# A change to a kernel

A Trainium2 kernel in Tile. Each change is traced through the code before it is run; then its result is given, and at the end why.

## The inputs

From the reference program:

~~~python
D_MODEL = 1024
BATCH = 1
SEQ = 1024
DEPTH = 2
DEC_BATCH = 8
DEC_SEQ = 1
PAST_LEN = 8192
PAGE_SIZE = 128
N_HYB_LAYERS = (DEPTH + 1) // 2
N_SSM_LAYERS = DEPTH // 2
CONV_WIDTH = 4
CHUNK = 64
NORM_EPS = 1e-6
GDN_HEADS = 4
GDN_KEY_DIM = 128
GDN_VAL_DIM = 128
GDN_QKV_DIM = GDN_HEADS * (2 * GDN_KEY_DIM + GDN_VAL_DIM)
GDN_OUT_DIM = GDN_HEADS * GDN_VAL_DIM
RET_HEADS = 4
RET_KEY_DIM = 64
RET_VAL_DIM = 128
RET_OUT_DIM = RET_HEADS * RET_VAL_DIM
ROPE_BASE = 10000.0
HYB_MIX_DIM = GDN_OUT_DIM + RET_OUT_DIM
HYB_IN_SIZES = (GDN_QKV_DIM, GDN_OUT_DIM, GDN_HEADS, GDN_HEADS,
                RET_HEADS * RET_KEY_DIM, RET_HEADS * RET_KEY_DIM, RET_OUT_DIM, RET_OUT_DIM)
HYB_IN_DIM = sum(HYB_IN_SIZES)
SSM_INNER = 2 * D_MODEL
SSM_HEAD_DIM = 64
SSM_HEADS = SSM_INNER // SSM_HEAD_DIM
SSM_GROUPS = 4
SSM_HEADS_PER_GROUP = SSM_HEADS // SSM_GROUPS
SSM_STATE = 128
SSM_CONV_DIM = SSM_INNER + 2 * SSM_GROUPS * SSM_STATE
SSM_IN_DIM = sum(SSM_IN_SIZES)
~~~

The reference program's inputs, by name, type and shape:

~~~text
x_prompt: float32 [1, 1024, 1024]
x_sample: float32 [8, 1, 1024]
state_gdn: float32 [1, 8, 4, 128, 128]
state_gdn_conv: float32 [1, 8, 3, 1536]
state_ret: float32 [1, 8, 4, 64, 128]
state_ssm: float32 [1, 8, 32, 128, 64]
state_ssm_conv: float32 [1, 8, 3, 3072]
norm_mix: float32 [2, 1024]
norm_mlp: float32 [2, 1024]
norm_final: float32 [1024]
w_in_hyb: float32 [1, 1024, 3592]
gdn_conv_w: float32 [1, 4, 1536]
gdn_a_log: float32 [1, 4]
gdn_dt_bias: float32 [1, 4]
gdn_norm_w: float32 [1, 128]
ret_norm_w: float32 [1, 512]
w_out_hyb: float32 [1, 1024, 1024]
w_in_ssm: float32 [1, 1024, 5152]
ssm_conv_w: float32 [1, 4, 3072]
ssm_conv_b: float32 [1, 3072]
ssm_dt_bias: float32 [1, 32]
ssm_a_log: float32 [1, 32]
ssm_d: float32 [1, 32]
ssm_norm_w: float32 [1, 2048]
w_out_ssm: float32 [1, 2048, 1024]
mlp_w1: float32 [2, 1024, 4096]
mlp_w2: float32 [2, 4096, 1024]
~~~

## The kernel

This version passes the check below. Parts that the changes do not touch are left out, as marked.

~~~python
import math
from contextlib import ExitStack
import numpy as np
import concourse.bass as bass
import concourse.tile as tile
from concourse import mybir
F32 = mybir.dt.float32
F32R = mybir.dt.float32r
BF16 = mybir.dt.bfloat16
AF = mybir.ActivationFunctionType
ALU = mybir.AluOpType
AX = mybir.AxisListType
PSUM = bass.MemoryType.PSUM
P = 128
T = 1032
SEQ = 1024
NDEC = 8
NW = 344
# ... lines 19 to 43 left out
HF = 15
# ... lines 45 to 47 left out
for _n, _w in (("perm", 128), ("rdt", 512), ("qdec", 256), ("kdec", 4), ("gend", 2), ("gcol", 2), ("gam", 4),
               ("hmask", 2), ("bmask", 16)):
# ... lines 50 to 52 left out
class Kern:
    def __init__(self, ctx, tc, I, O):
        self.ctx, self.tc, self.nc, self.I, self.O = ctx, tc, tc.nc, I, O
        nc = self.nc
        self.cp = ctx.enter_context(tc.tile_pool(name="cp", bufs=1))
        self.wp = ctx.enter_context(tc.tile_pool(name="wp", bufs=1))
        self.xp = ctx.enter_context(tc.tile_pool(name="xp", bufs=1))
        self.pp = ctx.enter_context(tc.tile_pool(name="pp", bufs=1, space=PSUM))
        c0 = self.cp.tile([P, 516], F32, name="c0")
        nc.sync.dma_start(c0, I["c0"])
        self.ident = c0[:, 0:128]
# ... lines 64 to 68 left out
        nc.sync.dma_start(self.vec, I["vec"])
# ... lines 70 to 75 left out
    def pg(self, n=NW):
        return self.pp.tile([P, 512], F32, tag="g", name="pg", bufs=3)
    def pm(self):
        return self.pp.tile([P, 512], F32, tag="m", name="pm", bufs=3)
    def load_w(self, src, n, normw=None, lo_eng=None):
        nc = self.nc
        raw = self.wp.tile([P, 512], F32, tag="raw", name="raw", bufs=3)
        nc.sync.dma_start(raw[:, :n], src)
        if normw is not None:
            r3 = raw[:, :n].rearrange("p (k c) -> p k c", k=4)
            nc.gpsimd.tensor_tensor(out=r3, in0=r3, in1=normw.unsqueeze(2).to_broadcast([P, 4, n // 4]), op=ALU.mult)
        hi = self.wp.tile([P, 512], F32R, tag="hl", name="whi", bufs=6)
        lo = self.wp.tile([P, 512], F32R, tag="hl", name="wlo", bufs=6)
# ... lines 89 to 96 left out
    def gemm_tile(self, src, M, normw, evict):
        pss = [self.pg() for n in range(3)]
        for kh in range(2):
            hi, lo = self.load_w(src[:, kh * 4 * M:(kh + 1) * 4 * M], 4 * M, None if normw is None else normw[:, kh * 4:kh * 4 + 4])
            for n in range(3):
                for k4 in range(4):
                    k = kh * 4 + k4
                    s = slice(k4 * M, (k4 + 1) * M)
                    self.mm3(pss[n][:M, :NW], hi[:, s], lo[:, s], self.xh[k][:, NSL[n]], self.xl[k][:, NSL[n]],
                             k == 0, k == KT - 1)
        for n in range(3):
            evict(n, pss[n][:M, :NW])
    def gemm_flush(self, src, ah, al, evict):
        for m in range(8):
            hi, lo = self.load_w(src[m], 512, None, self.nc.gpsimd)
            for n in range(3):
                ps = self.pg()
# ... lines 114 to 132 left out
    def rsqrt(self, out, src, tp, name):
# ... lines 134 to 136 left out
        while len(v.shape) < len(sh):
            v = v.unsqueeze(2)
# ... lines 139 to 160 left out
    def load_x(self):
        nc, tc = self.nc, self.tc
        with tc.tile_pool(name="lx", bufs=1) as tp:
            ssq = tp.tile([P, T], F32, name="ssq0")
            for m in range(KT):
                xr = tp.tile([P, T], F32, tag="xr", name="xr", bufs=4)
                nc.sync.dma_start(xr, self.I["xT"][:, m, :])
# ... lines 168 to 170 left out
    def softplus(self, out, x, tp, tag, bufs=None):
# ... lines 172 to 209 left out
    def layer(self, l):
        tc = self.tc
        nk = 16 if l else 8
        with ExitStack() as es:
# ... lines 214 to 217 left out
            with tc.tile_pool(name=f"mix{l}", bufs=1, reuse_waits="tile") as gp:
# ... lines 219 to 228 left out
        raw = tp.tile([P, T], F32, tag="mraw", name="mraw", bufs=2)
# ... lines 230 to 236 left out
    def hyb_mixers(self, gp):
        nc, tc, I, O = self.nc, self.tc, self.I, self.O
        st = self.gdn_setup(gp)
        self.ret_setup(gp, st)
        wi = iter(range(28))
        def proj(dst, off=0):
            normw = self.V("mix0", 0, 8)
            def ev(n, ps):
                nc.vector.tensor_tensor(out=dst[:, off + n * NW:off + (n + 1) * NW], in0=ps, in1=self.rstd_bc[:, NSL[n]], op=ALU.mult)
            self.gemm_tile(I["wih"][next(wi)], 128, normw, ev)
        def gate(k):
            z = gp.tile([P, T], F32, tag="z", name="z", bufs=3)
            proj(z)
            self.silu2(z, 0.5, gp)
            nc.gpsimd.tensor_scalar(out=st["dz"][:, k, :], in0=z[:, SEQ:T], scalar1=1.0, scalar2=None, op0=ALU.mult)
            return z
        def head(h):
            feat = {}
            for i, kind in enumerate("qkv"):
                ti = i * 4 + h
                xc = gp.tile([P, 3 + T], F32, tag="xc", name="xc", bufs=2)
                nc.gpsimd.memset(xc[:, 0:3], 0.0)
                proj(xc, 3)
                nc.gpsimd.tensor_scalar(out=st["gco"][:, ti, :], in0=xc[:, 3 + 1021:3 + 1032], scalar1=1.0, scalar2=None, op0=ALU.mult)
                f = gp.tile([P, T], F32, tag="f", name="f" + kind, bufs=4)
                self.conv_silu(f, xc, st["gst"][:, ti], lambda i, ti=ti: st["cwh"][:, ti * 4 + i:ti * 4 + i + 1], None, gp)
                nc.gpsimd.tensor_scalar(out=st["dqkv"][:, i, h, :], in0=f[:, SEQ:T], scalar1=1.0, scalar2=None, op0=ALU.mult)
                feat[kind] = f
            feat["z"] = gate(h)
            self.gdn_head(gp, h, feat, st)
            nc.gpsimd.dma_start(self.spill[h], feat["z"][:, 0:SEQ])
        def ret(t):
            rr = []
            for i in range(2):
                f = gp.tile([P, T], F32, tag="f", name="rf", bufs=4)
                normw = self.V("mix0", 0, 8)
                raw = gp.tile([P, 3 + T], F32, tag="xc", name="xr", bufs=2)
                proj(raw)
# ... lines 275 to 281 stand in the diff
                    nc.gpsimd.tensor_tensor(out=f[:, NSL[n]], in0=raw[:, NSL[n]], in1=cs[:, 0, :], op=ALU.mult)
                    nc.vector.tensor_tensor(out=f[:, NSL[n]], in0=f[:, NSL[n]], in1=b, op=ALU.add)
                nc.gpsimd.tensor_scalar(out=st["drqk"][:, i, t, :], in0=f[:, SEQ:T], scalar1=1.0, scalar2=None, op0=ALU.mult)
                rr.append(f)
            vv = []
            for j in range(2):
                f = gp.tile([P, T], F32, tag="f", name="rv", bufs=4)
                proj(f)
# ... lines 290 to 295 stand in the diff
        head(0)
        head(1)
# ... lines 298 to 308 stand in the diff
        nc.sync.dma_start(c1f, I["c1"])
        c1 = gp.tile([P, 7 * 128], BF16, name="c1")
        nc.vector.tensor_copy(c1, c1f)
        mask = {b: c1[:, i * 128:(i + 1) * 128] for i, b in enumerate([1] + MASK_STEPS)}
        gst = gp.tile([P, 12, 3, NDEC], F32, name="gst")
        nc.sync.dma_start(gst, I["gconv"])
        gco = gp.tile([P, 12, 11], F32, name="gco")
        cwh = gp.tile([P, 48], F32, name="cwh")
        nc.vector.tensor_scalar(out=cwh, in0=self.V("gcw", 0, 48), scalar1=0.5, scalar2=None, op0=ALU.mult)
        gnh = gp.tile([P, 5], F32, name="gnh")
        nc.vector.tensor_scalar(out=gnh, in0=self.V("gnw", 0, 5), scalar1=0.5, scalar2=None, op0=ALU.mult)
        dqkv = gp.tile([P, 3, 4, NDEC], F32, name="dqkv")
        dz = gp.tile([P, 8, NDEC], F32, name="dz")
        normw = self.V("mix0", 0, 8)
        ba = gp.tile([8, T], F32, tag="row", name="ba")
        self.gemm_tile(I["wba"], 8, normw, lambda n, ps: nc.vector.tensor_tensor(
            out=ba[:, NSL[n]], in0=ps, in1=self.rstd_bc[:8, NSL[n]], op=ALU.mult))
        bt = gp.tile([P, 9, 8], F32, name="bt")
        nc.gpsimd.memset(bt, 0.0)
        pt = self.pm()
        for c in range(9):
            w = 128 if c < 8 else 8
            nc.tensor.transpose(pt[:w, c * 8:c * 8 + 8], ba[:, c * 128:c * 128 + w], self.ident[:8, :8])
        nc.scalar.copy(bt[:, 0:8, :], pt[:, 0:64].rearrange("p (c k) -> p c k", c=8))
        nc.scalar.copy(bt[:8, 8, :], pt[:8, 64:72])
        beta = gp.tile([P, 9, 4], F32, name="beta")
        nc.scalar.activation(beta, bt[:, :, 0:4], AF.Tanh, scale=0.5)
        nc.vector.tensor_scalar(out=beta, in0=beta, scalar1=0.5, scalar2=0.5, op0=ALU.mult, op1=ALU.add)
        ga = gp.tile([P, 9, 4], F32, name="ga")
        nc.vector.tensor_tensor(out=ga, in0=bt[:, :, 4:8], in1=self.V("gdtb", 0, 4).unsqueeze(1).to_broadcast([P, 9, 4]), op=ALU.add)
# ... lines 339 to 342 left out
        nc.vector.scalar_tensor_tensor(out=g, in0=g, scalar=-1.0, in1=ea.unsqueeze(1).to_broadcast([P, 9, 4]), op0=ALU.mult, op1=ALU.mult)
# ... lines 344 to 374 left out
    def ps2(self):
        return self.pp.tile([P, 512], F32, tag="s", name="ps", bufs=2)
    def gdn_head(self, gp, h, feat, st):
        nc = self.nc
        v, a, g, t = nc.vector, nc.scalar, nc.gpsimd, nc.tensor
        ident = self.ident
        def half(name):
            return gp.tile([P, 4, 128], F32, tag="hf", name=name, bufs=HF)
        def pair(name):
            return gp.tile([P, 2, 128], F32, tag="xw", name=name, bufs=6)
        def bc(x, n=4):
            return x.unsqueeze(2).to_broadcast([P, n, 128])
        def b3(x, n=4):
            return x.unsqueeze(1).to_broadcast([P, n, 128])
        def v3(x):
            return x.rearrange("p (c k) -> p c k", k=128)
        B = []
        for bi in range(2):
# ... lines 393 to 395 left out
            for kind in "kqv":
# ... lines 397 to 399 left out
                if kind == "v":
                    V = half("V")
# ... lines 402 to 405 left out
                ss = gp.tile([P, 4], F32, tag="ss" + kind, name="ss" + kind, bufs=2)
                v.tensor_reduce(out=ss, in_=sq, axis=AX.X, op=ALU.add)
                v.tensor_scalar(out=ss, in0=ss, scalar1=EPS, scalar2=None, op0=ALU.add)
                rr = gp.tile([P, 4], F32, tag="rr" + kind, name="rr" + kind, bufs=2)
                self.rsqrt(rr, ss, gp, "rr")
# ... lines 411 to 416 left out
            for kind in "kq":
# ... lines 418 to 433 left out
            pk = self.pm()
            for j in range(4):
                t.matmul(pk[:, j * 128:(j + 1) * 128], lhsT=fT["k"][:, j, :], rhs=fT["k"][:, j, :], start=True, stop=True)
            for j in range(4):
                v.scalar_tensor_tensor(out=LT[:, j, :], in0=pk[:, j * 128:(j + 1) * 128], scalar=st["beta"][:, c0 + j, h:h + 1],
                                       in1=DT[:, j, :], op0=ALU.mult, op1=ALU.mult)
            pk = self.pm()
            for j in range(4):
                t.matmul(pk[:, j * 128:(j + 1) * 128], lhsT=fT["k"][:, j, :], rhs=fT["q"][:, j, :], start=True, stop=True)
            v.tensor_tensor(out=QD, in0=v3(pk), in1=DT, op=ALU.mult)
# ... lines 444 to 446 left out
            B.append(dict(V=V, Kd=Kd, kT=fT["k"], qT=fT["q"], LT=LT, QD=QD, XT=XT))
        units = [(B[bi], slice(2 * i, 2 * i + 2)) for bi in range(2) for i in range(2)]
        for b in MASK_STEPS:
            Xs, Ws = [], []
            for u, s in units:
# ... lines 452 to 456 left out
                Xs.append(X)
            for (u, s), X in zip(units, Xs):
# ... lines 459 to 463 left out
                Ws.append(W)
# ... lines 465 to 469 left out
        S = None
        for bi in range(2):
            u = B[bi]
# ... lines 473 to 475 left out
            for j in range(4):
# ... lines 477 to 480 left out
                if S is not None:
                    t.matmul(p1[:, 0:128], lhsT=u["kT"][:, j, :], rhs=S, start=True, stop=True)
                    t.matmul(p1[:, 128:256], lhsT=u["qT"][:, j, :], rhs=S, start=True, stop=True)
# ... lines 484 to 496 left out
                Sn = gp.tile([P, 128], F32, tag="S", name="S", bufs=3)
                if S is not None:
                    v.scalar_tensor_tensor(out=Sn, in0=S, scalar=col("egend"), in1=p3[:, 0:128], op0=ALU.mult, op1=ALU.add)
# ... lines 500 to 503 left out
                S = Sn
            sq = gp.tile([P, 4, 128], F32, tag="Y", name="sqy", bufs=3)
            a.activation(sq, Y, AF.Square)
            ss = gp.tile([P, 4], F32, tag="ssy", name="ssy", bufs=2)
            v.tensor_reduce(out=ss, in_=sq, axis=AX.X, op=ALU.add)
            v.tensor_scalar(out=ss, in0=ss, scalar1=1.0 / 128, scalar2=EPS, op0=ALU.mult, op1=ALU.add)
            rr = gp.tile([P, 4], F32, tag="rry", name="rry", bufs=2)
            self.rsqrt(rr, ss, gp, "rry")
# ... lines 512 to 517 left out
        nc.sync.dma_start(self.O["pgdn"][h], S)
    def gdn_decode(self, gp, st):
        nc = self.nc
        v, a, g, t = nc.vector, nc.scalar, nc.gpsimd, nc.tensor
        ident = self.ident
        dq, dz = st["dqkv"], st["dz"]
        def small(name, sh):
            return gp.tile(sh, F32, name=name)
        sq = small("dsq", [P, 2, 32])
        a.activation(sq, dq[:, 0:2].rearrange("p i h b -> p i (h b)"), AF.Square)
        ps = self.pm()
        t.matmul(ps[:64, 0:56], lhsT=sq.rearrange("p i k -> p (i k)"), rhs=self.ones[:, :56], start=True, stop=True)
        rs = small("drs", [64, 1])
        v.tensor_scalar(out=rs, in0=ps[:64, 0:1], scalar1=EPS, scalar2=None, op0=ALU.add)
        self.rsqrt(rs, rs, gp, "drs")
        v.tensor_scalar(out=rs[0:32], in0=rs[0:32], scalar1=128.0 ** -0.5, scalar2=None, op0=ALU.mult)
        ps = self.pm()
        t.matmul(ps[:, 0:64], lhsT=rs[:, 0:1].to_broadcast([64, P]), rhs=ident[:64, :64], start=True, stop=True)
        kq = small("dkq", [P, 32, 2])
        for i in range(2):
            v.tensor_tensor(out=kq[:, :, 1 - i], in0=ps[:, i * 32:i * 32 + 32], in1=dq[:, i].rearrange("p h b -> p (h b)"), op=ALU.mult)
        bg = small("dbg2", [8, 2, 4, 8])
        for i, src in enumerate((st["beta"], st["g"])):
            v.tensor_tensor(out=bg[:, i], in0=src[:8, 8, :].unsqueeze(2).to_broadcast([8, 4, 8]),
                            in1=ident[:8, :8].unsqueeze(1).to_broadcast([8, 4, 8]), op=ALU.mult)
        ps = self.pm()
        t.matmul(ps[:, 0:64], lhsT=self.ones[:8, :], rhs=bg.rearrange("p i h b -> p (i h b)"), start=True, stop=True)
        be = small("dbe", [P, 32])
        v.tensor_copy(be, ps[:, 0:32])
        eg = small("deg", [P, 32])
        a.activation(eg, ps[:, 32:64], AF.Exp)
        pr = small("dpr", [P, 32])
        v.tensor_tensor(out=pr, in0=kq[:, :, 0], in1=kq[:, :, 1], op=ALU.mult)
        pqk = self.pm()
# ... lines 552 to 563 stand in the diff
        v.tensor_tensor(out=d, in0=dq[:, 2].rearrange("p h b -> p (h b)"), in1=d, op=ALU.subtract)
        v.tensor_tensor(out=d, in0=d, in1=be, op=ALU.mult)
        y = small("dy", [P, 32])
        v.tensor_tensor(out=y, in0=pk3[:, :, 1], in1=eg, op=ALU.mult)
        y2 = small("dy2", [P, 32])
        v.tensor_tensor(out=y2, in0=pqk[:, 0:32], in1=d, op=ALU.mult)
        v.tensor_tensor(out=y, in0=y, in1=y2, op=ALU.add)
        pt = self.pm()
        t.transpose(pt[:32, 0:128], d, ident)
# ... lines 573 to 589 stand in the diff
        v, a, t = nc.vector, nc.scalar, nc.tensor
        n = f"dn{k0}"
        if centre:
            pm = self.pm()
            t.matmul(pm[:, 0:32], lhsT=self.ones, rhs=y, start=True, stop=True)
            mean = gp.tile([P, 32], F32, name=n + "m")
            v.tensor_scalar(out=mean, in0=pm[:, 0:32], scalar1=1.0 / 128, scalar2=None, op0=ALU.mult)
            v.tensor_tensor(out=y, in0=y, in1=mean, op=ALU.subtract)
        sq = gp.tile([P, 32], F32, name=n + "s")
        a.activation(sq, y, AF.Square)
        ps = self.pm()
        t.matmul(ps[:32, 0:56], lhsT=sq, rhs=self.ones[:, :56], start=True, stop=True)
        rs = gp.tile([32, 1], F32, name=n + "r")
        v.tensor_scalar(out=rs, in0=ps[:32, 0:1], scalar1=1.0 / 128, scalar2=EPS, op0=ALU.mult, op1=ALU.add)
        self.rsqrt(rs, rs, gp, "dn")
        ps = self.pm()
        t.matmul(ps[:, 0:32], lhsT=rs[:, 0:1].to_broadcast([32, P]), rhs=self.ident[:32, :32], start=True, stop=True)
        v.tensor_tensor(out=y, in0=y, in1=ps[:, 0:32], op=ALU.mult)
        for h in range(4):
            v.scalar_tensor_tensor(out=self.dmix[:, k0 + h, :], in0=y[:, h * 8:h * 8 + 8], scalar=wh[:, wcols[h]:wcols[h] + 1],
                                   in1=dz[:, k0 + h, :], op0=ALU.mult, op1=ALU.mult)
    def ret_setup(self, gp, st):
        nc = self.nc
        c2 = gp.tile([P, RC_N], F32, name="c2")
        nc.sync.dma_start(c2, self.I["c2"])
        for n, (o, w) in RC.items():
            st[n] = c2[:, o:o + w]
        st["drqk"] = gp.tile([P, 2, 2, NDEC], F32, name="drqk")
        st["drv"] = gp.tile([P, 4, NDEC], F32, name="drv")
    def ret_pair(self, gp, t2, qf, kf, vf, gg, st):
        nc = self.nc
        v, a, g, t = nc.vector, nc.scalar, nc.gpsimd, nc.tensor
        ident = self.ident
        def half(name):
            return gp.tile([P, 4, 128], F32, tag="hf", name=name, bufs=HF)
        def v3(x):
            return x.rearrange("p (c k) -> p c k", k=128)
        S = None
        for bi in range(2):
# ... lines 629 to 634 left out
            v.tensor_tensor(out=kd.rearrange("p c (h k) -> p c h k", h=2), in0=pt.rearrange("p (c h k) -> p c h k", c=4, h=2),
                            in1=st["kdec"][:, 2 * t2:2 * t2 + 2].unsqueeze(1).unsqueeze(3).to_broadcast([P, 4, 2, 64]), op=ALU.mult)
            V = []
            for j2 in range(2):
# ... lines 639 to 641 left out
                V.append(half("rV"))
                a.copy(V[j2], v3(pt))
            qd = half("rqd")
            g.tensor_tensor(out=qd, in0=qf[:, cols].rearrange("p (c k) -> p c k", c=4),
                            in1=st["qdec"][:, t2 * 128:t2 * 128 + 128].unsqueeze(1).to_broadcast([P, 4, 128]), op=ALU.mult)
            M = []
            for j2 in range(2):
# ... lines 649 to 653 left out
                k = 2 * t2 + j2
                M.append(half("rM"))
                v.tensor_tensor(out=M[j2], in0=v3(p1), in1=st["rdt"][:, k * 128:k * 128 + 128].unsqueeze(1).to_broadcast([P, 4, 128]), op=ALU.mult)
            p2 = [self.ps2() for j2 in range(2)]
            for j in range(4):
                for j2 in range(2):
                    r = slice(64 * j2, 64 * j2 + 64)
                    o = p2[j2][:, j * 128:j * 128 + 128]
                    t.matmul(o, lhsT=M[j2][:, j, :], rhs=V[j2][:, j, :], start=True, stop=S is None)
                    if S is not None:
                        t.matmul(o, lhsT=qd[r, j, :], rhs=S[r, :], start=False, stop=True)
# ... lines 665 to 668 left out
                Sn = gp.tile([P, 128], F32, tag="S", name="rS", bufs=3)
                if S is None:
                    v.tensor_copy(Sn, p3[:, 0:128])
                else:
                    v.scalar_tensor_tensor(out=Sn, in0=S, scalar=st["gend"][:, t2:t2 + 1], in1=p3[:, 0:128], op0=ALU.mult, op1=ALU.add)
                S = Sn
            for j2 in range(2):
                k = 2 * t2 + j2
# ... lines 677 to 681 left out
                v.tensor_tensor(out=y, in0=yp, in1=mean.unsqueeze(2).to_broadcast([P, 4, 128]), op=ALU.subtract)
                sq = half("rsq")
                a.activation(sq, y, AF.Square)
                ss = gp.tile([P, 4], F32, tag="ssy", name="rss", bufs=2)
                v.tensor_reduce(out=ss, in_=sq, axis=AX.X, op=ALU.add)
                v.tensor_scalar(out=ss, in0=ss, scalar1=1.0 / 128, scalar2=EPS, op0=ALU.mult, op1=ALU.add)
                rr = gp.tile([P, 4], F32, tag="rry", name="rry", bufs=2)
                self.rsqrt(rr, ss, gp, "rry")
                g.tensor_tensor(out=y, in0=y, in1=rr.unsqueeze(2).to_broadcast([P, 4, 128]), op=ALU.mult)
                pt = self.ps2()
                for j in range(4):
                    t.transpose(pt[:, j * 128:(j + 1) * 128], y[:, j, :], ident)
                z = gg[j2][:, cols]
                v.scalar_tensor_tensor(out=z, in0=pt, scalar=st["gnh"][:, 1 + k:2 + k], in1=z, op0=ALU.mult, op1=ALU.mult)
        nc.sync.dma_start(self.O["pret"][t2], S)
    def ret_decode(self, gp, st):
        nc = self.nc
        v, a, g, t = nc.vector, nc.scalar, nc.gpsimd, nc.tensor
        ident = self.ident
        def small(name, sh):
            return gp.tile(sh, F32, name=name)
        qm, km = small("rqm", [P, 2, 2, 8]), small("rkm", [P, 2, 2, 8])
        for i, dst in enumerate((qm, km)):
            v.tensor_tensor(out=dst, in0=st["drqk"][:, i].unsqueeze(2).to_broadcast([P, 2, 2, 8]),
                            in1=st["hmask"].unsqueeze(1).unsqueeze(3).to_broadcast([P, 2, 2, 8]), op=ALU.mult)
        v.tensor_scalar(out=km, in0=km, scalar1=0.125, scalar2=None, op0=ALU.mult)
        pr = small("rpr", [P, 32])
        v.tensor_tensor(out=pr, in0=qm.rearrange("p t h b -> p (t h b)"), in1=km.rearrange("p t h b -> p (t h b)"), op=ALU.mult)
        pqk = self.pm()
        t.matmul(pqk[:, 0:32], lhsT=self.ones, rhs=pr, start=True, stop=True)
# ... lines 712 to 723 stand in the diff
        v.tensor_tensor(out=y2, in0=pqk[:, 0:32], in1=drv, op=ALU.mult)
        yf = y.rearrange("p h b -> p (h b)")
        v.tensor_tensor(out=y.rearrange("p (t h) b -> p t h b", t=2), in0=pk[:, 0:32].rearrange("p (t b h) -> p t h b", t=2, b=8, h=2),
                        in1=st["gam"].rearrange("p (t h) -> p t h", t=2).unsqueeze(3).to_broadcast([P, 2, 2, 8]), op=ALU.mult)
        v.tensor_tensor(out=yf, in0=yf, in1=y2, op=ALU.add)
        pt = self.pm()
        t.transpose(pt[:32, 0:128], drv, ident)
# ... lines 731 to 746 stand in the diff
        normw = self.V("mlp%d" % l, 0, 8)
        with tc.tile_pool(name=f"mlp{l}", bufs=1, reuse_waits="tile") as tp:
            ssq = tp.tile([P, T], F32, name="ssqm")
            parts = {}
            def up(t):
                hi = tp.tile([P, T], F32R, tag="a2", name="ahi", bufs=14)
                lo = tp.tile([P, T], F32R, tag="a2", name="alo", bufs=14)
                parts[t] = (hi, lo)
                def ev(n, ps):
                    s = NSL[n]
                    r = tp.tile([P, NW], F32, tag="r", name="r", bufs=4)
                    nc.vector.scalar_tensor_tensor(out=r, in0=ps, scalar=0.0, in1=self.rstd_bc[:, s], op0=ALU.max, op1=ALU.mult)
                    nc.scalar.activation(hi[:, s], r, AF.Square)
                    nc.gpsimd.tensor_tensor(out=r, in0=r, in1=r, op=ALU.mult)
                    nc.vector.tensor_tensor(out=lo[:, s], in0=r, in1=hi[:, s].bitcast(F32), op=ALU.subtract)
                self.gemm_tile(I["w1"][l, t], 128, normw, ev)
            def down(b):
                ks = range(4 * b, 4 * b + 4)
                def ev(m, n, ps):
                    s = acc[m][:, NSL[n]]
                    nc.vector.tensor_tensor(out=s, in0=s, in1=ps, op=ALU.add)
                    if b == HID // 4 - 1:
                        if last:
                            self.square_piece(m, n, s, ssq, tp)
                        else:
                            self.split_piece(m, n, s, ssq, tp)
                self.gemm_flush(I["w2"][l, b], [parts[k][0] for k in ks], [parts[k][1] for k in ks], ev)
# ... lines 774 to 781 left out
            if last:
                for m in range(KT):
                    y = tp.tile([P, T], F32, tag="a2", name="yo", bufs=14)
                    nc.vector.scalar_tensor_tensor(out=y, in0=acc[m], scalar=self.V("fin", m), in1=self.rstd_bc, op0=ALU.mult, op1=ALU.mult)
                    nc.sync.dma_start(self.O["yT"][:, m, :], y)
    def out_proj(self, name, nblk, order):
        nc, tc = self.nc, self.tc
        with tc.tile_pool(name="op" + name, bufs=1, reuse_waits="tile") as tp:
            ssq = tp.tile([P, T], F32, name="ssq" + name)
            for blk in range(nblk):
                parts = [self.load_mixed(k, tp, self.dmix[:, k, :]) for k in order[blk * 4:blk * 4 + 4]]
                def ev(m, n, ps, blk=blk):
# ... lines 794 to 802 left out
                self.gemm_flush(self.I[name][blk], [p[0] for p in parts], [p[1] for p in parts], ev)
            self.rstd_from(ssq, tp)
    def ssm_setup(self, gp):
        nc, I = self.nc, self.I
        st = {}
        gst = gp.tile([P, 24, 3, NDEC], F32, name="sst")
        nc.sync.dma_start(gst, I["sconv"])
# ... lines 810 to 815 left out
        nc.sync.dma_start(c3, I["c3"])
# ... lines 817 to 819 left out
        raw = gp.tile([32, T], F32, tag="row", name="dtraw", bufs=1)
        self.gemm_tile(I["wdt"], 32, self.V("mix1", 0, 8), lambda n, ps: nc.vector.tensor_tensor(
            out=raw[:, NSL[n]], in0=ps, in1=self.rstd_bc[:32, NSL[n]], op=ALU.mult))
        sh = [P, 9, 32]
        x = gp.tile(sh, F32, tag="hf", name="sx", bufs=SHF)
# ... lines 825 to 831 left out
        nc.vector.tensor_tensor(out=x, in0=x, in1=self.V("sdtb", 0, 32).unsqueeze(1).to_broadcast(sh), op=ALU.add)
        dt = gp.tile(sh, F32, name="dt")
        self.softplus(dt, x, gp, "hf", SHF)
        ea = gp.tile([P, 32], F32, name="sea")
        nc.scalar.activation(ea, self.V("salog", 0, 32), AF.Exp)
        g = gp.tile(sh, F32, tag="hf", name="sg", bufs=SHF)
        nc.vector.scalar_tensor_tensor(out=g, in0=dt, scalar=-1.0, in1=ea.unsqueeze(1).to_broadcast(sh), op0=ALU.mult, op1=ALU.mult)
# ... lines 839 to 849 left out
        nc.scalar.activation(egend.rearrange("p c h -> p (c h)"), pc[:, 256:512], AF.Exp)
        ghl = gp.tile([P, 8, 64], F32, tag="hf", name="sghl", bufs=SHF)
        ghr = gp.tile([P, 8, 32], F32R, tag="hf", name="sghr", bufs=SHF)
        nc.scalar.copy(ghr, gc)
        nc.scalar.copy(ghl[:, :, 0:32], ghr.bitcast(F32))
        nc.vector.tensor_tensor(out=ghl[:, :, 32:64], in0=gc, in1=ghr.bitcast(F32), op=ALU.subtract)
        grow = gp.tile([64, SEQ], F32R, tag="row", name="sgrow", bufs=1)
        for half in range(2):
            pt = self.pm()
            for j in range(4):
                nc.tensor.transpose(pt[:64, j * 128:(j + 1) * 128], ghl[:, half * 4 + j, :], self.ident)
            nc.scalar.copy(grow[:, half * 512:half * 512 + 512], pt[:64, :])
        sel = gp.tile([64, 32], F32R, name="ssel")
        nc.vector.tensor_tensor(out=sel, in0=self.ident[:64, 0:32], in1=self.ident[:64, 32:64], op=ALU.add)
        gd = gp.tile([8, 8, 32], F32, tag="hf", name="gd", bufs=SHF)
        nc.vector.tensor_tensor(out=gd, in0=g[:8, 8, :].unsqueeze(1).to_broadcast([8, 8, 32]),
                                in1=self.ident[:8, :8].unsqueeze(2).to_broadcast([8, 8, 32]), op=ALU.mult)
        pd = self.pm()
        nc.tensor.matmul(pd[:, 0:256], lhsT=self.ones[:8, :], rhs=gd.rearrange("p b h -> p (b h)"), start=True, stop=True)
        egb = gp.tile([P, 8, 32], F32, name="egb")
        nc.scalar.activation(egb.rearrange("p b h -> p (b h)"), pd[:, 0:256], AF.Exp)
        pt = self.pm()
        nc.tensor.transpose(pt[:32, 0:8], dt[:8, 8, :], self.ident[:8, :8])
        nc.tensor.transpose(pt[:32, 8:16], g[:8, 8, :], self.ident[:8, :8])
        dg = gp.tile([32, 16], F32, name="dgd")
        nc.scalar.copy(dg, pt[:32, 0:16])
        st.update(dt=dt, gc=gc, kdf=kdf, egend=egend, grow=grow, sel=sel, egb=egb, dg=dg)
        return st
# ... lines 878 to 895 stand in the diff
            B = gp.tile([P, T], F32, tag="bc", name="B", bufs=3)
# ... lines 897 to 913 stand in the diff
        nc = self.nc
        v, a, t = nc.vector, nc.scalar, nc.tensor
        ps = self.ps2()
        pv = ps[:, 0:504].rearrange("p (c k) -> p c k", c=9)
        for c in range(9):
            w = 128 if c < 8 else 8
            cs = slice(c * 128, c * 128 + w)
            sq = gp.tile([P, 4, 128], F32, tag="hf", name="nsq", bufs=SHF)
            a.activation(sq[:, :, 0:w], x[:, :, cs], AF.Square)
            nc.gpsimd.tensor_tensor(out=sq[:, 0:2, 0:w], in0=sq[:, 0:2, 0:w], in1=sq[:, 2:4, 0:w], op=ALU.add)
            nc.gpsimd.tensor_tensor(out=sq[:, 0, 0:w], in0=sq[:, 0, 0:w], in1=sq[:, 1, 0:w], op=ALU.add)
            t.matmul(pv[:w, c, :], lhsT=sq[:, 0, 0:w], rhs=self.ones[:, :56], start=True, stop=True)
        rs = gp.tile([P, 9], F32, tag="nrs", name="nrs", bufs=2)
        for sl, w in ((slice(0, 8), 128), (slice(8, 9), 8)):
            v.tensor_scalar(out=rs[:w, sl], in0=pv[:w, sl, 0], scalar1=1.0 / 512, scalar2=EPS, op0=ALU.mult, op1=ALU.add)
            self.rsqrt(rs[:w, sl], rs[:w, sl], gp, "nrs")
        for half in range(2):
            cols = slice(half * 512, half * 512 + 512)
            pb = self.ps2()
            for j in range(4):
                c = half * 4 + j
                t.matmul(pb[:, j * 128:(j + 1) * 128], lhsT=rs[:, c:c + 1].to_broadcast([P, P]), rhs=self.ident, start=True, stop=True)
            for i in range(4):
                v.scalar_tensor_tensor(out=x[:, i, cols], in0=x[:, i, cols], scalar=self.V("snw", g * 4 + i), in1=pb, op0=ALU.mult, op1=ALU.mult)
        pb = self.ps2()
        t.matmul(pb[:, 0:8], lhsT=rs[:8, 8:9].to_broadcast([8, P]), rhs=self.ident[:8, :8], start=True, stop=True)
        for i in range(4):
            v.scalar_tensor_tensor(out=self.dmix[:, g * 4 + i, :], in0=x[:, i, SEQ:T], scalar=self.V("snw", g * 4 + i), in1=pb[:, 0:8], op0=ALU.mult, op1=ALU.mult)
    def ssd_group(self, gp, g, x, B, C, st):
        nc = self.nc
        v, a, gs, t = nc.vector, nc.scalar, nc.gpsimd, nc.tensor
        ident = self.ident
        hs = slice(g * 8, g * 8 + 8)
        def half(name):
            return gp.tile([P, 512], F32, tag="hf", name=name, bufs=SHF)
        def h64(ap):
            return ap.unsqueeze(2).to_broadcast([P, 8, 64])
# ... lines 951 to 953 left out
        v.tensor_copy(selg, st["sel"][:, hs].bitcast(F32).unsqueeze(2).to_broadcast([64, 8, 64]))
        selg = selg.rearrange("p h k -> p (h k)")
        self.ssd_decode(gp, g, x, B, C, st, half, selg)
        S = None
        for u in range(4):
# ... lines 959 to 961 left out
            for j in range(2):
# ... lines 963 to 970 left out
                xdt.append(xd)
                xd2.append(x2)
# ... lines 973 to 975 left out
            for j in range(2):
                cc = slice((c0 + j) * 128, (c0 + j + 1) * 128)
                t.transpose(pt[:, j * 128:(j + 1) * 128], B[:, cc], ident)
                t.matmul(pt[:, 256 + j * 128:256 + (j + 1) * 128], lhsT=B[:, cc], rhs=C[:, cc], start=True, stop=True)
            a.copy(bt, pt[:, 0:256].rearrange("p (c k) -> p c k", c=2))
            v.tensor_tensor(out=sc, in0=pt[:, 256:512].rearrange("p (c k) -> p c k", c=2),
                            in1=st["causal"].unsqueeze(1).to_broadcast([P, 2, 128]), op=ALU.mult)
# ... lines 983 to 993 left out
            for j in range(2):
                a.activation(E[j], E[j], AF.Exp, scale=-1.0)
                (v if j else gs).tensor_tensor(out=E[j], in0=E[j], in1=sc[:, j, :].unsqueeze(1).to_broadcast([P, 8, 128]), op=ALU.mult)
# ... lines 997 to 1005 left out
            for j in range(2):
# ... lines 1007 to 1015 left out
                if S is not None:
                    pi = self.ps2()
                    for i in range(4):
                        t.matmul(pi[:, i * 128:(i + 1) * 128], lhsT=S[:, i * 128:(i + 1) * 128], rhs=C[:, cc], start=True, stop=True)
# ... lines 1020 to 1025 left out
                Sn = gp.tile([P, 512], F32, tag="S", name="S", bufs=2)
                if S is None:
                    v.tensor_copy(Sn, pS)
                else:
                    gs.tensor_tensor(out=v64(Sn), in0=v64(S), in1=h64(st["egend"][:, c, hs]), op=ALU.mult)
                    v.tensor_tensor(out=Sn, in0=Sn, in1=pS, op=ALU.add)
                S = Sn
        nc.gpsimd.dma_start(self.O["pssm"][g], S)
    def ssd_decode(self, gp, g, x, B, C, st, half, selg):
        nc = self.nc
        v, a, gs, t = nc.vector, nc.scalar, nc.gpsimd, nc.tensor
        ident = self.ident
# ... lines 1038 to 1041 left out
        Bd, Cd = B[:, dec], C[:, dec]
# ... lines 1043 to 1050 left out
        v.tensor_tensor(out=cm, in0=st["eye8"], in1=Cd.unsqueeze(1).to_broadcast([P, 8, 8]), op=ALU.mult)
# ... lines 1052 to 1075 left out
        v.tensor_tensor(out=b24, in0=pt[:24, 0:128].unsqueeze(1).to_broadcast([24, 8, 128]),
                        in1=st["rows24"][:24, :].unsqueeze(2).to_broadcast([24, 8, 128]), op=ALU.mult)
        pc = self.ps2()
        for b in range(8):
            s = half("dS")
            nc.sync.dma_start(s, self.I["sstate"][g, b])
            t.matmul(pc[:8, :], lhsT=cm[:, b, :], rhs=s, start=b == 0, stop=b == 7)
            gs.tensor_tensor(out=s.rearrange("p (h k) -> p h k", h=8), in0=s.rearrange("p (h k) -> p h k", h=8),
                             in1=st["egb"][:, b, g * 8:g * 8 + 8].unsqueeze(2).to_broadcast([P, 8, 64]), op=ALU.mult)
            po = self.pm()
            t.matmul(po, lhsT=b24[:, b, :], rhs=x24, start=True, stop=True)
            v.tensor_tensor(out=s, in0=s, in1=po, op=ALU.add)
            nc.gpsimd.dma_start(self.O["sssm"][g, b], s)
# ... lines 1089 to 1095 left out
        v.tensor_tensor(out=xd, in0=xd, in1=pcb[:, 0:8].unsqueeze(1).to_broadcast([P, 4, 8]), op=ALU.mult)
# ... lines 1097 to 1099 left out
def build(tc, I, O):
    with ExitStack() as ctx:
        k = Kern(ctx, tc, I, O)
# ... lines 1103 to 1105 left out
def const_arrays():
# ... lines 1107 to 1132 left out
    put("gcol", np.exp(lg[hh]))
# ... lines 1134 to 1136 left out
    put("bmask", ((j[:, None, None] // 16 == np.arange(2)[None, :, None]) & (j[:, None, None] % 8 == np.arange(8)[None, None, :])).astype(f))
# ... lines 1138 to 1148 left out
def pack(inp):
# ... lines 1150 to 1164 left out
    d["gstate"] = A["state_gdn"][0].transpose(1, 2, 0, 3)
    d["rstate"] = A["state_ret"][0].reshape(NDEC, 2, P, P).transpose(1, 2, 0, 3)
# ... lines 1167 to 1172 left out
    d["wis"] = np.stack([tile_m(w, c) for c in cols])
# ... lines 1174 to 1201 left out
OUTS = {"yT": (P, KT, T), "pgdn": (4, P, P), "gco": (P, 12, 11), "gsto": (P, 12, 3, NDEC), "pret": (2, P, P),
        "pssm": (4, P, 512), "sco": (P, 24, 11), "ssto": (P, 24, 3, NDEC), "sgdn": (4, P, NDEC, P),
        "sret": (2, P, NDEC, P), "sssm": (4, NDEC, P, 512)}
def unpack(r):
# ... lines 1206 to 1211 left out
    gp, gs = conv(r["gco"], r["gsto"], 1536)
    sp, ss = conv(r["sco"], r["ssto"], 3072)
    out += [r["pgdn"][None, None], gp, r["pret"].reshape(1, 1, 4, 64, P),
            r["pssm"].reshape(4, P, 8, 64).transpose(0, 2, 1, 3).reshape(1, 1, 32, P, 64), sp,
            r["sgdn"].transpose(2, 0, 1, 3)[None], gs,
            r["sret"].transpose(2, 0, 1, 3).reshape(1, NDEC, 4, 64, P),
            r["sssm"].reshape(4, NDEC, P, 8, 64).transpose(1, 0, 3, 2, 4).reshape(1, NDEC, 32, P, 64), ss]
    return tuple(np.ascontiguousarray(o) for o in out)
def kernel(**inputs):
# ... lines 1221 to 1224 left out
    I = {n: nc.dram_tensor(n, a.shape, mybir.dt.from_np(a.dtype), kind="ExternalInput").ap() for n, a in arrays.items()}
    O = {n: nc.dram_tensor("o_" + n, s, F32, kind="ExternalOutput").ap() for n, s in OUTS.items()}
    with tile.TileContext(nc) as tc:
        build(tc, I, O)
    r = run_bass_kernel_spmd(nc, [arrays], core_ids=[0]).results[0]
    return unpack({n: r["o_" + n] for n in OUTS})
~~~

## The check

Each version is built for the chip and then run in the instruction-level simulator with its race detector on. The run must end, and the outputs must be finite and agree with the reference within bounds. A version can fail by a data race, a semaphore race, a deadlock, NaN or inf, wrong values, a read of memory that it has not written, or a refusal by the build. The simulator fills memory that was never written with NaN and refuses most reads of bytes that still belong to an earlier tile. Tile gives a tile its slot at its first write; tiles of one tag take their slots in the order in which the code first writes them, while other ready work may be reordered; a deadlock over slots is found when the kernel is built. The race detector takes semaphore waits and drains, with what follows from them, as order. Queue order serves between TensorE's matmuls and transposes, except in the row-tile case below; on another engine it does not order a compute instruction's write after an earlier compute instruction's read, whatever the distance. It also counts as data races, when nothing orders them, two engines on one PSUM bank and 32-partition quadrant, reads included; two matmuls from different row tiles of one tiling mode into one bank and quadrant; and two Pool instructions in which different Q7 cores both read or both write the same 16 partitions, the cores being counted from each operand's start partition. A wait on an engine's compute instruction covers its earlier compute instructions. Most reads of SBUF or PSUM bytes last written under another tensor's name are refused, padding included.

## Change 1, to the kernel above

~~~diff
--- before.py
+++ after.py
@@ -275,7 +275,7 @@
                 for n in range(3):
                     cs = gp.tile([P, 2, NW], F32, tag="cs", name="cs", bufs=2)
                     nc.sync.dma_start(cs, I["rope"][n])
-                    pp = self.pm()
+                    pp = self.pg()
                     nc.tensor.matmul(pp[:, :NW], lhsT=st["perm"], rhs=raw[:, NSL[n]], start=True, stop=True)
                     b = gp.tile([P, NW], F32, tag="rb", name="rb", bufs=1)
                     nc.vector.tensor_tensor(out=b, in0=pp[:, :NW], in1=cs[:, 1, :], op=ALU.mult)
@@ -290,6 +290,8 @@
                 nc.gpsimd.tensor_scalar(out=st["drv"][:, 2 * t + j, :], in0=f[:, SEQ:T], scalar1=1.0, scalar2=None, op0=ALU.mult)
                 vv.append(f)
             gg = [gate(4 + 2 * t + j) for j in range(2)]
+            if t == 1:
+                self.ret_decode(gp, st)
             self.ret_pair(gp, t, rr[0], rr[1], vv, gg, st)
             for j in range(2):
                 nc.gpsimd.dma_start(self.spill[4 + 2 * t + j], gg[j][:, 0:SEQ])
@@ -298,11 +300,10 @@
         ret(0)
         head(2)
         head(3)
-        ret(1)
         nc.sync.dma_start(O["gco"], st["gco"])
         nc.sync.dma_start(O["gsto"], st["gst"])
         self.gdn_decode(gp, st)
-        self.ret_decode(gp, st)
+        ret(1)
     def gdn_setup(self, gp):
         nc, tc, I, O = self.nc, self.tc, self.I, self.O
         c1f = gp.tile([P, 7 * 128], F32, tag="f", name="c1f", bufs=4)
@@ -552,12 +553,13 @@
         t.matmul(pqk[:, 0:32], lhsT=self.ones, rhs=pr, start=True, stop=True)
         S, pks = [], self.ps2()
         for h in range(4):
-            s = gp.tile([P, 8, 128], F32, tag="f", name="dS", bufs=4)
-            nc.sync.dma_start(s, self.I["gstate"][h])
-            S.append(s)
-            for b in range(8):
-                i = h * 8 + b
-                t.matmul(pks[:, 2 * i:2 * i + 2], lhsT=s[:, b, :], rhs=kq[:, i, :], start=True, stop=True)
+            for q in range(2):
+                s = gp.tile([P, 4, 128], F32, tag="hf", name="dS", bufs=HF)
+                nc.sync.dma_start(s, self.I["gstate"][h, :, q * 4:q * 4 + 4])
+                S.append(s)
+                for b in range(4):
+                    i = h * 8 + q * 4 + b
+                    t.matmul(pks[:, 2 * i:2 * i + 2], lhsT=s[:, b, :], rhs=kq[:, i, :], start=True, stop=True)
         pk3 = pks[:, 0:64].rearrange("p (i k) -> p i k", k=2)
         d = small("dd", [P, 32])
         v.tensor_tensor(out=d, in0=pk3[:, :, 0], in1=eg, op=ALU.mult)
@@ -573,17 +575,15 @@
         t.transpose(pt[:32, 128:256], kq[:, :, 0], ident)
         dkT = small("dkT", [32, 256])
         a.copy(dkT, pt[:32, 0:256])
-        for h in range(4):
-            dm = gp.tile([32, 8, 128], F32, tag="z", name="dm", bufs=3)
-            v.tensor_tensor(out=dm, in0=dkT[:, 0:128].unsqueeze(1).to_broadcast([32, 8, 128]),
-                            in1=ident[:32, h * 8:h * 8 + 8].unsqueeze(2).to_broadcast([32, 8, 128]), op=ALU.mult)
-            g.tensor_tensor(out=S[h], in0=S[h], in1=eg[:, h * 8:h * 8 + 8].unsqueeze(2).to_broadcast([P, 8, 128]), op=ALU.mult)
-            for i in range(2):
-                po = self.pm()
-                t.matmul(po, lhsT=dkT[:, 128:256], rhs=dm[:, i * 4:i * 4 + 4, :].rearrange("p b v -> p (b v)"), start=True, stop=True)
-                v.tensor_tensor(out=S[h][:, i * 4:i * 4 + 4, :], in0=S[h][:, i * 4:i * 4 + 4, :],
-                                in1=po.rearrange("p (b v) -> p b v", b=4), op=ALU.add)
-            nc.gpsimd.dma_start(self.O["sgdn"][h], S[h])
+        for i in range(8):
+            dm = gp.tile([32, 4, 128], F32, tag="hf", name="dm", bufs=HF)
+            v.tensor_tensor(out=dm, in0=dkT[:, 0:128].unsqueeze(1).to_broadcast([32, 4, 128]),
+                            in1=ident[:32, i * 4:i * 4 + 4].unsqueeze(2).to_broadcast([32, 4, 128]), op=ALU.mult)
+            g.tensor_tensor(out=S[i], in0=S[i], in1=eg[:, i * 4:i * 4 + 4].unsqueeze(2).to_broadcast([P, 4, 128]), op=ALU.mult)
+            po = self.pm()
+            t.matmul(po, lhsT=dkT[:, 128:256], rhs=dm.rearrange("p b v -> p (b v)"), start=True, stop=True)
+            v.tensor_tensor(out=S[i], in0=S[i], in1=po.rearrange("p (b v) -> p b v", b=4), op=ALU.add)
+            nc.gpsimd.dma_start(self.O["sgdn"][i // 2, :, i % 2 * 4:i % 2 * 4 + 4], S[i])
         self.decode_norm(gp, y, st["gnh"], [0] * 4, dz, 0, False)
     def decode_norm(self, gp, y, wh, wcols, dz, k0, centre):
         nc = self.nc
@@ -712,12 +712,13 @@
         pk = self.ps2()
         S = []
         for t2 in range(2):
-            s = gp.tile([P, 8, 128], F32, tag="f", name="drS", bufs=4)
-            nc.sync.dma_start(s, self.I["rstate"][t2])
-            S.append(s)
-            for b in range(8):
-                o = t2 * 16 + b * 2
-                t.matmul(pk[:, o:o + 2], lhsT=s[:, b, :], rhs=qm[:, t2, :, b], start=True, stop=True)
+            for q in range(2):
+                s = gp.tile([P, 4, 128], F32, tag="hf", name="drS", bufs=HF)
+                nc.sync.dma_start(s, self.I["rstate"][t2, :, q * 4:q * 4 + 4])
+                S.append(s)
+                for b in range(4):
+                    o = t2 * 16 + (q * 4 + b) * 2
+                    t.matmul(pk[:, o:o + 2], lhsT=s[:, b, :], rhs=qm[:, t2, :, q * 4 + b], start=True, stop=True)
         y = small("rdy", [P, 4, 8])
         y2 = small("rdy2", [P, 32])
         drv = st["drv"].rearrange("p h b -> p (h b)")
@@ -731,16 +732,16 @@
         t.transpose(pt[:32, 128:256], km.rearrange("p t h b -> p (t h b)"), ident)
         vk = small("rvk", [32, 256])
         a.copy(vk, pt[:32, 0:256])
-        for t2 in range(2):
-            dm = gp.tile([32, 8, 128], F32, tag="z", name="rdm", bufs=3)
-            v.tensor_tensor(out=dm, in0=vk[:, 0:128].unsqueeze(1).to_broadcast([32, 8, 128]),
-                            in1=st["bmask"][:32, t2 * 8:t2 * 8 + 8].unsqueeze(2).to_broadcast([32, 8, 128]), op=ALU.mult)
-            for i in range(2):
-                po = self.pm()
-                t.matmul(po, lhsT=vk[:, 128:256], rhs=dm[:, i * 4:i * 4 + 4, :].rearrange("p b v -> p (b v)"), start=True, stop=True)
-                ss = S[t2][:, i * 4:i * 4 + 4, :].rearrange("p b v -> p (b v)")
-                v.scalar_tensor_tensor(out=ss, in0=ss, scalar=st["gcol"][:, t2:t2 + 1], in1=po, op0=ALU.mult, op1=ALU.add)
-            nc.gpsimd.dma_start(self.O["sret"][t2], S[t2])
+        for i in range(4):
+            t2 = i // 2
+            dm = gp.tile([32, 4, 128], F32, tag="hf", name="rdm", bufs=HF)
+            v.tensor_tensor(out=dm, in0=vk[:, 0:128].unsqueeze(1).to_broadcast([32, 4, 128]),
+                            in1=st["bmask"][:32, i * 4:i * 4 + 4].unsqueeze(2).to_broadcast([32, 4, 128]), op=ALU.mult)
+            po = self.pm()
+            t.matmul(po, lhsT=vk[:, 128:256], rhs=dm.rearrange("p b v -> p (b v)"), start=True, stop=True)
+            ss = S[i].rearrange("p b v -> p (b v)")
+            v.scalar_tensor_tensor(out=ss, in0=ss, scalar=st["gcol"][:, t2:t2 + 1], in1=po, op0=ALU.mult, op1=ALU.add)
+            nc.gpsimd.dma_start(self.O["sret"][t2, :, i % 2 * 4:i % 2 * 4 + 4], S[i])
         self.decode_norm(gp, yf, st["gnh"], [1, 2, 3, 4], st["dz"], 4, True)
     def mlp(self, l, acc, last):
         nc, tc, I = self.nc, self.tc, self.I
@@ -878,18 +879,17 @@
     def ssm_mixers(self, gp):
         nc, I, O = self.nc, self.I, self.O
         st = self.ssm_setup(gp)
-        wi = iter(range(40))
         normw = self.V("mix1", 0, 8)
         def conv_tile(dst, ti):
             xc = gp.tile([P, 3 + T], F32, tag="xc", name="sxc", bufs=2)
             nc.gpsimd.memset(xc[:, 0:3], 0.0)
             def ev(n, ps):
                 nc.vector.tensor_tensor(out=xc[:, 3 + n * NW:3 + (n + 1) * NW], in0=ps, in1=self.rstd_bc[:, NSL[n]], op=ALU.mult)
-            self.gemm_tile(I["wis"][next(wi)], 128, normw, ev)
+            self.gemm_tile(I["wis"][ti // 4 * 10 + ti % 4 if ti < 16 else ti % 4 * 10 + ti // 4], 128, normw, ev)
             nc.gpsimd.tensor_scalar(out=st["gco"][:, ti, :], in0=xc[:, 3 + 1021:3 + 1032], scalar1=1.0, scalar2=None, op0=ALU.mult)
             self.conv_silu(dst, xc, st["gst"][:, ti], lambda i: st["cwh"][:, ti * 4 + i:ti * 4 + i + 1],
                            st["cwh"][:, 96 + ti:97 + ti], gp)
-        for g in range(4):
+        def xbc(g):
             x = gp.tile([P, 4, T], F32, tag="x", name="x", bufs=2)
             for i in range(4):
                 conv_tile(x[:, i, :], g * 4 + i)
@@ -897,17 +897,24 @@
             conv_tile(B, 16 + g)
             C = gp.tile([P, T], F32, tag="bc", name="C", bufs=3)
             conv_tile(C, 20 + g)
-            self.ssd_group(gp, g, x, B, C, st)
+            return x, B, C
+        def gates(g, x):
             for i in range(4):
                 z = gp.tile([P, T], F32, tag="z", name="sz", bufs=2)
                 def ev(n, ps, z=z):
                     nc.vector.scalar_tensor_tensor(out=z[:, NSL[n]], in0=ps, scalar=0.5, in1=self.rstd_bc[:, NSL[n]], op0=ALU.mult, op1=ALU.mult)
-                self.gemm_tile(I["wis"][next(wi)], 128, normw, ev)
+                self.gemm_tile(I["wis"][g * 10 + 6 + i], 128, normw, ev)
                 self.silu2(z, 1.0, gp)
                 nc.gpsimd.tensor_tensor(out=x[:, i, :], in0=x[:, i, :], in1=z, op=ALU.mult)
             self.ssd_norm(gp, g, x)
             for i in range(4):
                 nc.gpsimd.dma_start(self.spill[g * 4 + i], x[:, i, 0:SEQ])
+        cur = xbc(0)
+        for g in range(4):
+            self.ssd_group(gp, g, *cur, st)
+            nxt = xbc(g + 1) if g < 3 else None
+            gates(g, cur[0])
+            cur = nxt
         nc.sync.dma_start(O["sco"], st["gco"])
         nc.sync.dma_start(O["ssto"], st["gst"])
     def ssd_norm(self, gp, g, x):
~~~

### Trace

1. The hunks, in order.
 - a) The rope matmul takes `pp` from tag g instead of m (3 banks each).
 - b) `ret_decode` is called inside `ret(1)`, before `ret_pair`.
 - c) `ret(1)` moves after the `gco`/`gsto` stores and `gdn_decode`.
 - d) `gdn_decode` state: four [P,8,128] tiles of tag f become eight [P,4,128] tiles of tag hf.
 - e) `dm` moves from z to hf, as [32,4,128].
 - f) `ret_decode` loads: two f tiles become four hf tiles.
 - g) `rdm` moves from z to hf.
 - h) SSM: the iterator `wi` becomes explicit indices.
 - i) SSM: `xbc(g+1)` is issued between `ssd_group(g)` and `gates(g)`; tags x (2) and bc (3).

2. Rope bank. Could `pp` on tag g form a cycle with `gemm_tile`'s three banks? `proj(raw)` first-writes its three g tiles and evicts each to `raw` before the rope reads `raw`. Then pp0, pp1, pp2 take the three slots as the evictions free them. Each is freed by `b = pp * cs[:, 1, :]`, which needs only a `cs` buffer (2) and `rb` (1). `rb` is freed by the add into `f`. The next `proj` first-writes its banks later and waits on those reads. No edge points backward. The matmul writes 344 fp32 columns, 1376 bytes, inside one 2 KiB bank, with `start=True`; VectorE reads it under Tile's wait. PSUM stays at 3+3+2 = 8 banks.

3. Are the inputs of `ret_decode` complete when it is called at t == 1? It reads `drqk[:, i]` for both t, written by `ret(0)` and by the loop just above in `ret(1)`. It reads `drv` rows 0..3, where `2 * t + j` gives 0,1 in `ret(0)` and 2,3 just before. `decode_norm` with k0=4 reads `dz` rows 4..7, and `gate(4 + 2 * t + j)` has written 4,5 and then 6,7. The call follows the `gg = [...]` line, so all are written under the same names.

4. Does `gdn_decode`, now ahead of `ret(1)`, lack anything? It reads `dqkv` for heads 0..3, `dz[:, 0..3]`, `beta`, `g` and `gnh`, all ready after `head(3)`. Its `decode_norm` touches `dmix` 0..3; later gates write `dz` rows 6 and 7 only. The `gco` store follows head 3, which writes the last of the twelve `ti` rows; no `ret` writes `gco` or `gst`.

5. Slots of f and z inside `ret(1)`. rr holds two f tiles and vv two, so 4 of 4 are live through `ret_pair`. Would `ret_decode` ask for a fifth? The old `drS` carried tag f; the new line reads `tag="hf"`, so none is asked. z holds gg's two of three, and `rdm` is also hf. The fault that a bare move of the call would cause does not arise.

6. hf in `gdn_decode`, HF = 15. Eight `dS` are written first, and all stay live until their stores. dm0..dm6 take slots 9..15. dm7 is tile 16 and needs a freed slot. S[0] is freed after its output DMA, which depends on dm0, the po matmul and the add; dm0 is also freed by that matmul. None of these waits on dm7. Earlier `gdn_head` tiles of hf end within `gdn_head` and do not wait on decode. In `ret_decode`, 4 states plus 4 dm make 8 of 15, and `ret_pair`'s hf tiles are first written after them. The states free by stores that need nothing of `ret_pair`. No cycle.

7. gdn indices. Tile number is 2h+q. The load `gstate[h, :, q*4:q*4+4]` from (h, key, batch, value) gives [128,4,128]. First matmul: i=0, columns 0:2. Middle, h=2 q=1 b=0: i=20, columns 40:42. Last, h=3 q=1 b=3: i=31, columns 62:64. In the update, `i * 4` equals h*8+q*4, so `ident[:32, i*4:i*4+4]` picks rows 4i..4i+3 and `eg` has the matching four columns. At i=7 that is 28:32. `po` is [128,512], viewed as 4×128. The store for i=7 goes to `sgdn[3, :, 4:8]`. The eight stores cover the output once.

8. ret indices. Load for t2=1,q=1: `rstate[1, :, 4:8]`; matmul columns run from 16+8=24 to 30:32, rhs `qm[:, 1, :, 4..7]`. `bmask` is 16 wide, flattened as (t2, batch), so `i * 4` = t2*8+q*4; i=3 gives 12:16. `gcol` column is i//2. Stores split `sret` into four disjoint pieces.

9. Operands and stale bytes. `dm` fills 32 partitions of an hf slot and the matmul reads only those, contraction 32 on both sides. Each state is wholly DMA-written (2048 bytes per partition, the slot size) before the matmul, Pool or VectorE touches it. The Pool multiply has SBUF operands only, the same 128 partitions in and out, so each Q7 core stays on its own 16, as the Trainium skill describes for GPSIMD. The PSUM adds are on VectorE with one PSUM input.

10. Weight order. The old iterator per group was x 0..3, B 4, C 5, z 6..9. New: ti=0 → 0; ti=7 → 13; ti=15 → 33. B: ti=16+g → g*10+4, so 19 → 34. C: ti=20+g → `ti % 4 * 10 + ti // 4` = g*10+5, so 23 → 35. Gates: g*10+6+i, up to 39. Identical mapping. `ti` is an argument of `conv_tile`, so its lambda captures correctly.

11. SSM slots. x0 slot 1, B0 and C0 two of three bc. After `ssd_group(0)`, x1 takes slot 2, B1 the third bc, and C1 waits for B0 or C0, whose readers all come in `ssd_group(0)`. `gates(0)` uses x0 and ends with its spill. Then x2 waits for x0's spill, while x1 is live; B2 and C2 need slots freed by `ssd_group(0)` and `ssd_group(1)`, both earlier. In the last trip `nxt` is None. No wait points forward. The call `ssd_group(gp, g, *cur, st)` places x, B, C, st in order.

12. Does the gap between `ssd_group(g)` and `gates(g)` let anything overwrite x? x(g) keeps its slot through the spill reads, and x(g+1) is a separate tile. The hf temporaries of norm are each first written later in code order. The bodies of `silu2` and `conv_silu` are left out.

13. Forecast. Each moved read has its writer before it, indices match at the ends, and pools do not grow. The riskiest new access is `ret_decode` inside `ret(1)` with all f tiles live, closed by `tag="hf", name="drS", bufs=HF`. Next is C1 on bc, closed by `ssd_group(0)` preceding it. A pass is expected; the remaining risk lies in unprinted helpers.

Verdict before the run: it passes the check (chance of passing: 88 in 100).

### Result

The version passed the check.

## Why change 1 passed

A near version deadlocked:

~~~text
DeadlockException: Deadlock detected!
Tile drS_6451 (needed by I-6452, InstDMACopy from kernel.py::717) is waiting for a slot of tag 'f' of pool 'mix0' (bufs=4); all of that tag's slots are held by rf_5815, rf_5934, rv_6053, rv_6147.
Tile whi_6944 (needed by I-6946, InstTensorCopy from kernel.py::89) is waiting for a slot of tag 'hl' of pool 'wp' (bufs=6); all of that tag's slots are held by whi_6791, whi_6842, whi_6893, wlo_6792, wlo_6843, wlo_6894.
Tile raw_7095 (needed by I-7096, InstDMACopy from kernel.py::83) is waiting for a slot of tag 'raw' (without tag= or offset=, a tile's tag is its name) of pool 'wp' (bufs=3); all of that tag's slots are held by raw_6942, raw_6993, raw_7044.
[cut]
~~~

From that version to this one (the hunks that bear on the fault; 3 others are left out):

~~~diff
--- before.py
+++ after.py
@@ -714,10 +713,11 @@
         S = []
         for t2 in range(2):
-            s = gp.tile([P, 8, 128], F32, tag="f", name="drS", bufs=4)
-            nc.sync.dma_start(s, self.I["rstate"][t2])
-            S.append(s)
-            for b in range(8):
-                o = t2 * 16 + b * 2
-                t.matmul(pk[:, o:o + 2], lhsT=s[:, b, :], rhs=qm[:, t2, :, b], start=True, stop=True)
+            for q in range(2):
+                s = gp.tile([P, 4, 128], F32, tag="hf", name="drS", bufs=HF)
+                nc.sync.dma_start(s, self.I["rstate"][t2, :, q * 4:q * 4 + 4])
+                S.append(s)
+                for b in range(4):
+                    o = t2 * 16 + (q * 4 + b) * 2
+                    t.matmul(pk[:, o:o + 2], lhsT=s[:, b, :], rhs=qm[:, t2, :, q * 4 + b], start=True, stop=True)
         y = small("rdy", [P, 4, 8])
         y2 = small("rdy2", [P, 32])
~~~

The riskiest point is the call `self.ret_decode(gp, st)` placed ahead of `self.ret_pair(...)` in `ret(1)`. At that point the two `rf` and two `rv` tiles fill tag f (`bufs=4`), and `ret_pair`, which takes them as arguments, comes later. A fifth f tile first written in `ret_decode` would have to wait for work behind it. `ret_pair` in turn is held up by tag order: its `p2` tiles of tag s (`bufs=2`) are first written after `pk = self.ps2()` of `ret_decode`, whose first matmul reads `drS`. That last link is likely, since the message names only tiles and holders.

The near version still had `tag="f", name="drS", bufs=4`. Its message says `drS_6451` waits for a slot of f held by `rf_5815, rf_5934, rv_6053, rv_6147`. The waits of `whi_6944` and `raw_7095` are likely later work backing up.

The passing line is `s = gp.tile([P, 4, 128], F32, tag="hf", name="drS", bufs=HF)`. Four half-size states and four `rdm` tiles make 8 tiles against HF = 15, and their stores need nothing from `ret_pair`. The deciding rule, from the check text and the message, is that a tile takes its slot at its first write and tiles of a tag are first written in code order. In the original kernel the same f line was safe because `ret_decode` ran after `ret(1)` had finished.

On a chip. No chip run of this version is shown, and a pass in the simulator leaves that open.

The trace in hindsight. The forecast was right. Step 5 decided it: four of four f slots are live through `ret_pair`, and `drS` now asks for hf. It even named the failure of a bare move, which the near run shows. Recounts hold: `dm7` is hf tile 16 of the decode, matmul columns end at 62:64 and 30:32, and the weight indices give 13, 33, 34 and 35. Step 6's claim about earlier `gdn_head` tiles and step 12 rest partly on left-out lines. The pass settles for the build and simulator the doubts on the rope bank, the hf cycle, the SSM reordering and the unprinted helpers.

To carry over. When a call is moved ahead of the consumer of live tiles, count the live tiles of every tag the call allocates from. A new tile in a full tag deadlocks if its slot is freed only by work that cannot proceed before the call.
